# A change to a kernel

A Trainium2 kernel in Tile for eight cores. Each change is traced through the code before it is run; then its result is given, and at the end why.

## The inputs

From the reference program:

~~~python
D_MODEL = 1024
BATCH = 1
SEQ = 512
DEPTH = 2
N_EVEN = (DEPTH + 1) // 2
N_ODD = DEPTH // 2
NORM_EPS = 1e-6
D_FF = 4 * D_MODEL
LRU_WIDTH = D_MODEL // 2
LRU_BLOCKS = 8
LRU_BLOCK = LRU_WIDTH // LRU_BLOCKS
CONV_WIDTH = 4
LRU_C = 8.0
RWKV_WIDTH = D_MODEL // 2
RWKV_HEAD = 64
RWKV_HEADS = RWKV_WIDTH // RWKV_HEAD
DECAY_LORA = 64
AAA_LORA = 64
GATE_LORA = 128
RWKV_LN_EPS = 64e-5
RWKV_COLS = 3 * RWKV_WIDTH + DECAY_LORA + AAA_LORA + GATE_LORA
AB_IN = 2 * LRU_WIDTH + RWKV_COLS
RET_HEADS = 4
RET_QK = D_MODEL
RET_V = 2 * D_MODEL
RET_DK = RET_QK // RET_HEADS
RET_DV = RET_V // RET_HEADS
RET_CHUNK = 128
RET_EPS = 1e-6
ROPE_BASE = 10000.0
RET_IN = 2 * RET_QK + 2 * RET_V
kernel_name = "hybrid_rglru_rwkv7_retention_trunk"
~~~

The reference program's inputs, by name, type and shape, before any split over the cores:

~~~text
x: bfloat16 [1, 512, 1024]
norm_mix_pre: bfloat16 [2, 1024]
norm_mix_post: bfloat16 [2, 1024]
norm_ffn_pre: bfloat16 [2, 1024]
norm_ffn_post: bfloat16 [2, 1024]
ffn_w_in: bfloat16 [2, 1024, 4096]
ffn_w_out: bfloat16 [2, 4096, 1024]
ab_w_in: bfloat16 [1, 1024, 2816]
ab_w_out: bfloat16 [1, 1024, 1024]
lru_conv_w: bfloat16 [1, 4, 512]
lru_conv_b: bfloat16 [1, 512]
lru_wa: bfloat16 [1, 8, 64, 64]
lru_ba: bfloat16 [1, 512]
lru_wx: bfloat16 [1, 8, 64, 64]
lru_bx: bfloat16 [1, 512]
lru_lambda: bfloat16 [1, 512]
rwkv_mu: bfloat16 [1, 1792]
rwkv_w0: bfloat16 [1, 512]
rwkv_w2: bfloat16 [1, 64, 512]
rwkv_a0: bfloat16 [1, 512]
rwkv_a2: bfloat16 [1, 64, 512]
rwkv_g2: bfloat16 [1, 128, 512]
rwkv_k_k: bfloat16 [1, 512]
rwkv_k_a: bfloat16 [1, 512]
rwkv_r_k: bfloat16 [1, 512]
rwkv_ln_w: bfloat16 [1, 512]
rwkv_ln_b: bfloat16 [1, 512]
ret_w_in: bfloat16 [1, 1024, 6144]
ret_w_out: bfloat16 [1, 2048, 1024]
~~~

## The kernel

This version passes the check below. Parts that the changes do not touch are left out, as marked.

~~~python
import numpy as np
import concourse.bass as bass
from concourse import mybir
AF = mybir.ActivationFunctionType
OP = mybir.AluOpType
BF = mybir.dt.bfloat16
F32 = mybir.dt.float32
AX = mybir.AxisListType
RG = [list(range(8))]
ALL = ("core_a", "core_b", "hbm")
try:
    import ml_dtypes
    NPBF = ml_dtypes.bfloat16
except ImportError:
    import jax.numpy as _jnp
    NPBF = _jnp.bfloat16
def input_shard_spec():
    v = (None, ALL)
    return {
        "x": (None, ALL, None),
        "ffn_w_in": (None, None, ALL),
        "ffn_w_out": (None, ALL, None),
# ... lines 23 to 61 left out
def kernel(tc, ins, outs):
    nc = tc.nc
    out = outs[0]
    V, S, G, PE = nc.vector, nc.scalar, nc.gpsimd, nc.tensor
# ... lines 66 to 70 left out
    with tc.sbuf_pool(name="sb", bufs=1) as pool, tc.psum_pool(name="ps", bufs=8) as pp:
# ... lines 72 to 74 left out
        def T(shape, dt=F32, tag=None, bufs=1, main=False):
            cnt[0] += 1
            n = tag or ("t%d" % cnt[0])
            return (pool if main else cur[0]).tile(list(shape), dt, name="%s_%d" % (n, cnt[0]), tag=n, bufs=bufs)
        def P(shape=(128, 512), dt=F32):
            cnt[0] += 1
            return pp.tile(list(shape), dt, name="p%d" % cnt[0], tag="ps")
        pid = nc.sync.partition_id()
        def table(name):
            tc.keep_in_program_order(nc.scalar.preload_act_table_set(name))
        LNEXP, TANH = "natural_log_exp_and_others", "exp_and_others"
        def a2a(dst, src):
            with tc.collective(replica_groups=RG, shared_outs=[dst], sems=1) as co:
                (recv,) = co.sems
                inc = co.remote_dma_broadcast_einops(dst, src, remote_sem=recv, rearrange="R P S F -> S P R F")
                co.wait_inc(recv, inc, acquire=[dst])
        def allgather(*pairs):
            dsts = [d for d, _ in pairs]
            with tc.collective(replica_groups=RG, shared_outs=dsts, sems=len(pairs)) as co:
                incs = [co.remote_dma_broadcast_einops(d, s, remote_sem=sem, repeat="R P F -> S P R F")
                        for (d, s), sem in zip(pairs, co.sems)]
                for d, sem, inc in zip(dsts, co.sems, incs):
                    co.wait_inc(sem, inc, acquire=[d])
        class Exchange:
            def __init__(self, dsts):
                self.dsts = dsts
                self.cm = tc.collective(replica_groups=RG, shared_outs=dsts, sems=len(dsts))
                self.co = self.cm.__enter__()
                self.sems = list(self.co.sems)
                self.inc = {}
            def a2a(self, i, src):
                self.inc[i] = self.co.remote_dma_broadcast_einops(self.dsts[i], src, remote_sem=self.sems[i], rearrange="R P S F -> S P R F")
            def ag(self, i, src):
                self.inc[i] = self.co.remote_dma_broadcast_einops(self.dsts[i], src, remote_sem=self.sems[i], repeat="R P F -> S P R F")
            def wait(self):
                for i, inc in self.inc.items():
                    self.co.wait_inc(self.sems[i], inc, acquire=[self.dsts[i]])
                self.cm.__exit__(None, None, None)
        def flat(ap):
            return ap.rearrange("p k t -> p (k t)")
        def bc(g, n):
            return g.unsqueeze(2).to_broadcast([128, g.shape[1], n])
        def rowb(r, k):
            return r.unsqueeze(1).to_broadcast([128, k, r.shape[1]])
# ... lines 119 to 122 left out
        MUS, MUI, MLS = cst[:, 0:128], cst[:, 128:256], cst[:, 256:384]
        EYE, NEYE, BLK = cst[:, 384:512], cst[:, 512:640], cst[:, 640:768]
        SHUP, SHDN = cst[:, 768:896], cst[:, 896:1024]
        CEN = cst[:, 1024:1152]
# ... lines 127 to 135 left out
        names = ["rwkv_w0", "rwkv_a0", "rwkv_k_k", "rwkv_k_a", "rwkv_r_k", "lru_ba", "lru_bx", "lru_lambda", "lru_conv_b"]
        W0, A0, KK, KA, RK, BA, BX, LAM, CB, CW = range(10)
        MR, MK, MV, MDW, MDG = 13, 14, 15, 16, 17
        g2 = T([128, 64], BF)
        lnwb = T([128, 2, 64], BF)
        def load_w(o, base):
            nc.sync.dma_start(out=abw[:, :, o:o + 64], in_=wsrc[:, :, bass.ds(pid * 64 + base, 64)])
        nc.sync.dma_start(out=xo[:], in_=ins["x"][0, :, :])
        table(LNEXP)
        nc.sync.dma_start(out=EYE, in_=cst_d[:, 384:512])
        nc.sync.dma_start(out=gr0[:], in_=ins["norm_mix_pre"][:, :].rearrange("l (k p) -> (l k) p", p=128))
        nc.sync.dma_start(out=abw[:, :, 320:576], in_=wsrc[:, :, 2560:2816])
# ... lines 148 to 158 left out
        def load_rest():
            for j, base in ((2, 512), (0, 1024), (1, 2048)):
                nc.sync.dma_start(out=abw2[:, :, j, :], in_=wsrc[:, :, bass.ds(pid * 64 + base, 64)])
            nc.sync.dma_start(out=cst[:, 512:1152], in_=cst_d[:, 512:1152])
            nc.sync.dma_start(out=cst[:, 0:384], in_=cst_d[:, 0:384])
            for j, n in enumerate(["norm_mix_post", "norm_ffn_pre", "norm_ffn_post"]):
                nc.sync.dma_start(out=gr[j * 16:(j + 1) * 16, :], in_=ins[n][:, :].rearrange("l (k p) -> (l k) p", p=128))
            nc.sync.dma_start(out=g2[:], in_=ins["rwkv_g2"][0, :, :])
            nc.sync.dma_start(out=lnwb[:, 0, :], in_=ins["rwkv_ln_w"][0:1, :].partition_broadcast(128))
            nc.sync.dma_start(out=lnwb[:, 1, :], in_=ins["rwkv_ln_b"][0:1, :].partition_broadcast(128))
        abo = T([128, 8, 1024], BF, main=True)
        fi, fo = [], []
        for l in range(2):
            a = T([128, 8, 512], BF, main=True)
            b = T([128, 4, 1024], BF, main=True)
            fi.append(a)
            fo.append(b)
        rw = T([128, 8, 4, 256], BF, main=True)
        rot = T([128, 2, 512], BF, main=True)
        dmk = T([128, 3, 256], BF, main=True)
        ro = T([128, 16, 1024], BF, main=True)
        def load_in(l):
            nc.sync.dma_start(out=fi[l][:], in_=ins["ffn_w_in"][l, :, :].rearrange("(k p) c -> p k c", p=128))
        def load_out(l):
            nc.sync.dma_start(out=fo[l][:], in_=ins["ffn_w_out"][l, :, :].rearrange("(k p) c -> p k c", p=128))
        def load_ro(j):
            rosrc = ins["ret_w_out"][0, :, :].rearrange("(k p) c -> p k c", p=128)
            nc.sync.dma_start(out=ro[:, j * 4:(j + 1) * 4, :], in_=rosrc[:, j * 4:(j + 1) * 4, :])
# ... lines 187 to 206 left out
        def warm(n, w=512):
            pw_ = P()
            for i in range(n):
                PE.matmul(pw_[:, 0:w], ones[:], wones[:, 0:w], start=True, stop=True)
# ... lines 211 to 223 left out
        X = Exchange([xa[0][:].rearrange("p r k t -> p r (k t)"), la[:].rearrange("p r a t -> p r (a t)"), xa[1][:].rearrange("p r k t -> p r (k t)")])
# ... lines 225 to 229 left out
        V.tensor_tensor(ss[:, 2:3], ss[:, 0:1], ss[:, 1:2], OP.add)
        act(ss[:, 3:4], ss[:, 2:3], AF.Ln, scale=1.0 / 1024, bias=EPS[0:64])
        act(ss[:, 3:4], ss[:, 3:4], AF.Exp, scale=-0.5)
        dgl = T([64, 64], BF)
        V.tensor_scalar(dgl[:], EYE[0:64, 0:64], ss[:, 3:4], None, OP.mult)
        pxo = P((128, 8, 64), BF)
        for kt in range(8):
            PE.transpose(pxo[:, kt, :], xo[:, kt * 128:(kt + 1) * 128], EYE[0:64, 0:64])
        pg = P((128, 128), BF)
        PE.transpose(pg[:, 0:16], gr0[:], EYE[0:16, 0:16])
        gv = T([128, 4, 2, 8], main=True)
        gvf = gv[:].rearrange("p a l k -> p (a l k)")
# ... lines 242 to 244 left out
        for kt in range(8):
            i, o = ((0, kt) if kt < 4 else (1 + (kt - 4) // 2, kt % 2))
            PE.matmul(px[i][:, o, :], xo[:, kt * 128:(kt + 1) * 128], dgl[:], start=(o == 0), stop=True, skip_group_check=True)
        V.tensor_tensor(xn[:, 0:4, :], px[0][:], bc(gv[:, 0, 0, 0:4], 64), OP.mult)
        X.ag(0, flat(xn[:, 0:4, :]))
        V.tensor_tensor(xn[:, 4:6, :], px[1][:], bc(gv[:, 0, 0, 4:6], 64), OP.mult)
        for kt in (6, 7):
            act(xn[:, kt, :], px[2][:, kt - 6, :], AF.Copy, scale=gv[:, 0, 0, kt:kt + 1])
        warm(4, 128)
        plo = P((128, 2, 64))
        lo = T([128, 2, 64], BF)
        for a_ in range(2):
            for kt in range(8):
                PE.matmul(plo[:, a_, :], abw[:, kt, 320 + a_ * 128:448 + a_ * 128], xn[:, kt, :], start=(a_ == 0 and kt == 0), stop=(kt == 7), skip_group_check=True)
        V.tensor_copy(lo[:], plo[:])
        X.ag(1, lo[:].rearrange("p a t -> p (a t)"))
        X.ag(2, flat(xn[:, 4:8, :]))
        act(h[:], pxo[:], AF.Copy)
        X.wait()
        G.tensor_copy(abw2[0:1, 0, :, 0:1], la[0:1, 0, 0, 0:3].unsqueeze(2))
# ... lines 265 to 267 left out
        for hh in range(2):
# ... lines 269 to 274 left out
        for hh in range(2):
            PE.matmul(pv[hh * 64:hh * 64 + 64, :], vr[:], EYE[0:32, 0:32], start=True, stop=False, skip_group_check=True)
        PE.matmul(pv[:, MDW:MDW + 2], vdg[:], EYE[0:2, 0:2], start=False, stop=True, skip_group_check=True)
        vec = T([128, 32])
        V.tensor_copy(vec[:], pv[:])
        def vc(i):
            return vec[:, i:i + 1]
        om = T([128, 8])
        V.tensor_scalar(om[:, 0:5], vec[:, MR:MR + 5], -1.0, 1.0, OP.mult, OP.add)
        hv = T([128, 8])
        V.tensor_scalar(hv[:], vec[:, 0:8], 0.5, None, OP.mult)
        okh = T([128, 1])
        V.tensor_scalar(okh[:], vc(KA), -0.5, 1.0, OP.mult, OP.add)
        lm = T([128, 4])
        act(lm[:, 0:1], vc(LAM), AF.Abs)
        act(lm[:, 1:2], lm[:, 0:1], AF.Exp, scale=-1.0)
        act(lm[:, 2:3], lm[:, 1:2], AF.Ln, bias=1.0)
        V.tensor_scalar(lm[:, 3:4], vc(LAM), -1.0, 0.0, OP.mult, OP.max)
        cc = T([128, 2])
# ... lines 294 to 298 left out
        def group(col, halo, part=None, ps=None):
            ps = ps or P()
            for kt in (range(8) if part is None else range(part * 4, part * 4 + 4)):
                w = abw2[:, kt, col, :] if col < 3 else abw[:, kt, col:col + 64]
                xk = xa[kt // 4][:, :, kt % 4, :]
                for hh in range(2):
                    PE.matmul(ps[hh * 64:hh * 64 + 64, 3:259].rearrange("p (r t) -> p r t", r=4), w, xk[:, hh * 4:hh * 4 + 4, :],
                              start=(kt == 0), stop=(kt == 7), skip_group_check=True)
                if halo:
                    PE.matmul(ps[64:128, 3 - halo:3], w, xk[:, 3, 64 - halo:64], start=False, stop=(kt == 7), skip_group_check=True)
            if halo and part != 0:
                PE.matmul(ps[0:64, 3 - halo:3], w, z3[:, 0:halo], start=False, stop=True, skip_group_check=True)
            return ps
        def mix(ps, mi, dt=F32):
            t1 = T([128, 256], tag="mixt", bufs=3)
            act(t1[:], ps[:, 3:259], AF.Copy, scale=om[:, mi - MR:mi - MR + 1])
            o = T([128, 256], dt)
            V.scalar_tensor_tensor(o[:], ps[:, 2:258], vc(mi), t1[:], OP.mult, OP.add)
            return o
        def mix_lo(a_, mi, E):
            o = T([128, 8, 64], BF)
            c = la[:, :, a_, :]
            if a_ == 0:
                V.tensor_scalar(o[:], c, om[:, mi - MR:mi - MR + 1], None, OP.mult)
            else:
                act(o[:], c, AF.Copy, scale=om[:, mi - MR:mi - MR + 1])
            E.scalar_tensor_tensor(o[:, :, 1:64], c[:, :, 0:63], vc(mi), o[:, :, 1:64], OP.mult, OP.add)
            E.scalar_tensor_tensor(o[:, 1:8, 0], c[:, 0:7, 63], vc(mi), o[:, 1:8, 0], OP.mult, OP.add)
            return o[:].rearrange("p r t -> p (r t)")
        def half_mm(wi, rhs):
            ps = P()
            for hh in range(2):
                hs = slice(hh * 64, hh * 64 + 64)
                PE.matmul(ps[hs, 0:256], w2[hs, wi, :], rhs[hs, :], start=True, stop=True)
            return ps
        def lora_mm(wi, rows, rhs):
            ps = P()
            for hh in range(2):
                PE.matmul(ps[hh * 64:hh * 64 + 64, 0:256], w2[rows, wi, :], rhs[:, hh * 256:hh * 256 + 256], start=True, stop=True)
            return ps
        def t2(ap):
            return ap.rearrange("p (j t) -> p j t", j=2)
        order.__exit__(None, None, None)
        order = tc.manual_schedule(engines={mybir.EngineType.SP, mybir.EngineType.Activation, mybir.EngineType.PE, mybir.EngineType.DVE})
        order.__enter__()
        def dup(src):
            ps = P((128, 128))
            for hh in range(2):
                PE.matmul(ps[hh * 64:hh * 64 + 64, :], EYE[0:64, 0:64], src[:].rearrange("p a c -> p (a c)"), start=True, stop=True)
            return ps
        w2 = T([128, 4, 64], BF)
        ax_ps = group(192, 3, 0)
        dwa = mix_lo(0, MDW, V)
        tdw = T([64, 512], BF)
        dgt = [T([128, 8, 64], BF) for _ in range(2)]
        cg = la[:, :, 1, :]
        act(dgt[0][:], cg, AF.Copy, scale=om[:, MDG - MR:MDG - MR + 1])
        act(tdw[:], dwa[0:64], AF.Tanh)
        act(dgt[1][:], cg, AF.Copy, scale=vc(MDG))
        G.tensor_tensor(dgt[0][:, :, 1:64], dgt[0][:, :, 1:64], dgt[1][:, :, 0:63], OP.add)
        G.tensor_tensor(dgt[0][:, 1:8, 0], dgt[0][:, 1:8, 0], dgt[1][:, 0:7, 63], OP.add)
        dg = dgt[0][:].rearrange("p r t -> p (r t)")
        pw2 = dup(w2h)
        V.tensor_copy(w2[:, 0:2].rearrange("p a c -> p (a c)"), pw2[:])
        group(192, 3, 1, ax_ps)
        k_ps = group(64, 1, 0)
        pw = lora_mm(0, slice(0, 64), tdw)
        pa = lora_mm(1, slice(64, 128), dwa[64:128])
        lw = T([128, 256])
        act(lw[:], pw[:, 0:256], AF.Tanh, scale=0.5, bias=hv[:, W0:W0 + 1])
        cva = [T([128, 256]) for _ in range(4)]
        def conv(j):
            V.scalar_tensor_tensor(cva[j + 1][:], ax_ps[:, j:j + 256], vc(CW + j), cva[j][:], OP.mult, OP.add)
        V.tensor_scalar(cva[0][:], ax_ps[:, 3:259], vc(CW + 3), vc(CB), OP.mult, OP.add)
        conv(0)
        conv(1)
        group(64, 1, 1, k_ps)
        def mix_copy(ps, mi):
            t1 = T([128, 256], tag="mixt", bufs=3)
            act(t1[:], ps[:, 3:259], AF.Copy, scale=om[:, mi - MR:mi - MR + 1])
            return t1
        def mix_add(ps, mi, t1, dt=F32):
            o = T([128, 256], dt)
            V.scalar_tensor_tensor(o[:], ps[:, 2:258], vc(mi), t1[:], OP.mult, OP.add)
            return o
        k1 = mix_copy(k_ps, MK)
        th = T([128, 256])
        act(th[:], pa[:, 0:256], AF.Tanh, scale=0.5, bias=hv[:, A0:A0 + 1])
        act(dg, dg, AF.Tanh, scale=0.5)
        ce = -0.5 * float(np.exp(-0.5))
        V.tensor_scalar(lw[:], lw[:], ce, ce, OP.mult, OP.add)
        L = T([128, 256])
        V.tensor_tensor_scan(L[:], onesf[:], lw[:], 0.0, OP.mult, OP.add)
        L4 = L[:].rearrange("p (q t) -> p q t", t=64)
        Lm = T([128, 4])
        V.tensor_copy(Lm[:], L4[:, :, 32:33].rearrange("p q o -> p (q o)"))
        Lr = T([128, 256])
        V.tensor_tensor(Lr[:].rearrange("p (q t) -> p q t", t=64), L4, Lm[:].unsqueeze(2).to_broadcast([128, 4, 64]), OP.subtract)
        kp1 = T([128, 256])
        G.tensor_scalar(kp1[:], th[:], hv[:, KA:KA + 1], okh[:], OP.mult, OP.add)
        Lx = T([128, 256])
        G.tensor_tensor(Lx[:], Lr[:], lw[:], OP.subtract)
        conv(2)
        cvb = T([128, 256], BF)
        V.tensor_copy(cvb[:], cva[3][:])
        ag_ps = group(2, 0)
        pw2 = dup(w2x)
        r_ps = group(0, 1)
        v_ps = group(1, 1)
        agx, ag2 = T([128, 256]), T([128, 256])
        act(agx[:], ag_ps[:, 3:259], AF.Copy)
        act(ag2[:], ag_ps[:, 3:259], AF.Square)
        act(w2[:, 2:4].rearrange("p a c -> p (a c)"), pw2[:], AF.Copy)
        r1 = mix_copy(r_ps, MR)
        G.tensor_scalar(ag2[:], ag2[:], 0.044715, 1.0, OP.mult, OP.add)
        G.tensor_tensor(ag2[:], ag2[:], agx[:], OP.mult)
        eP, eN, eX = T([128, 256]), T([128, 256]), T([128, 256])
        act(eN[:], Lr[:], AF.Exp, scale=-1.0)
        act(eP[:], Lr[:], AF.Exp)
        act(eX[:], Lx[:], AF.Exp)
        v1 = mix_copy(v_ps, MV)
        kx = mix_add(k_ps, MK, k1)
        pr = half_mm(2, cvb)
        pi = half_mm(3, cvb)
        Tr, Ti, T2 = T([128, 256]), T([128, 256]), T([128, 256])
        act(Tr[:], pr[:, 0:256], AF.Tanh, scale=0.5, bias=hv[:, BA:BA + 1])
        kk2 = T([128, 256], BF)
        act(kk2[:], kx[:], AF.Square, scale=vc(KK))
        act(T2[:], Tr[:], AF.Tanh, scale=cc[:, 0:1], bias=cc[:, 0:1])
        act(Ti[:], pi[:, 0:256], AF.Tanh, scale=0.5, bias=hv[:, BX:BX + 1])
        pk = P()
        PE.matmul(pk[:, 0:256], BLK, kk2[:], start=True, stop=True)
        rx = mix_add(r_ps, MR, r1)
        bf_ = T([128, 256])
        V.scalar_tensor_tensor(bf_[:], th[:], 1.0, kx[:], OP.add, OP.mult)
        kp = T([128, 256])
        V.tensor_tensor(kp[:], kp1[:], kx[:], OP.mult)
        kt_ = T([128, 256], BF)
        V.tensor_tensor(kt_[:], kp[:], eN[:], OP.mult)
        ZR = T([128, 2, 2, 128], BF)
        V.tensor_tensor(ZR[:, :, 1, :], t2(rx[:]), t2(eP[:]), OP.mult)
        V.scalar_tensor_tensor(bf_[:], bf_[:], hv[:, KK:KK + 1], eN[:], OP.mult, OP.mult)
        agt = T([128, 256])
        act(agt[:], ag2[:], AF.Tanh, scale=0.7978845608028654)
        table(LNEXP)
        kn = T([128, 256])
        V.tensor_scalar(kn[:], pk[:, 0:256], 1e-24, None, OP.max)
        act(kn[:], kn[:], AF.Ln, scale=float(2.0 ** 30))
        act(kn[:], kn[:], AF.Exp, scale=-0.5, bias=C15)
        sdg = T([128, 512], BF)
        G.tensor_scalar(sdg[:], dg, 0.5, 0.5, OP.mult, OP.add)
        zf = T([128, 256])
        V.scalar_tensor_tensor(zf[:], kx[:], vc(KK), eX[:], OP.mult, OP.mult)
        vx = mix_add(v_ps, MV, v1, BF)
        pg = P((128, 128), BF)
        PE.transpose(pg[:, 0:48], gr[:], EYE[0:48, 0:48])
        V.tensor_copy(gvf[:, 16:64], pg[:, 0:48])
        rkb = T([128, 256], BF)
        V.scalar_tensor_tensor(rkb[:], rx[:], vc(RK), kp[:], OP.mult, OP.mult)
        iu = T([128, 256])
        V.scalar_tensor_tensor(iu[:], Ti[:], 1.0, cva[3][:], OP.add, OP.mult)
        gel = T([128, 256])
        V.scalar_tensor_tensor(gel[:], agt[:], 1.0, agx[:], OP.add, OP.mult)
        bt = T([128, 256], BF)
        V.tensor_tensor(bt[:], bf_[:], kn[:], OP.mult)
        V.tensor_tensor(ZR[:, :, 0, :], t2(zf[:]), t2(kn[:]), OP.mult)
        la, lb = T([128, 256]), T([128, 256])
        pt = P((128, 3, 2, 128), BF)
        def tok_t(n, src):
            for j in range(2):
                PE.transpose(pt[:, n, j, :], src[:, j * 128:(j + 1) * 128], EYE)
        warm(10, 128)
        psv = P((128, 2, 128))
        for j in range(2):
            PE.matmul(psv[:, j, :], vx[:, j * 128:(j + 1) * 128], CEN, start=True, stop=True)
        tok = T([128, 4, 2, 2, 64], BF)
        act(tok[:, 3].rearrange("p b c d -> p b (c d)"), psv[:], AF.Copy)
        tok_t(0, vx)
        tok_t(2, kt_)
        warm(12, 128)
        MLB = MLS.unsqueeze(1).to_broadcast([128, 2, 128])
        BT = T([128, 2, 2, 2, 128], BF)
        KT = T([128, 2, 2, 2, 128], BF)
        A0_ = T([128, 2, 2, 128], BF)
        psB, psK, psA = [P((128, 2, 2, 128)) for _ in range(2)], [P((128, 2, 2, 128)) for _ in range(2)], [P((128, 2, 128)) for _ in range(2)]
        def pair_mm(dst, lhs, rhs):
            for j in range(2):
                for hh in range(2):
                    hs = slice(hh * 64, hh * 64 + 64)
                    js = slice(j * 128, j * 128 + 128)
                    PE.matmul(dst[hh][:, j], lhs(hs, js, j), rhs(hs, js, j), start=True, stop=True)
        pair_mm(psB, lambda hs, js, j: bt[hs, js], lambda hs, js, j: ZR[hs, j, :, :])
        pair_mm(psA, lambda hs, js, j: ZR[hs, j, 0, :], lambda hs, js, j: bt[hs, js])
        pair_mm(psK, lambda hs, js, j: kt_[hs, js], lambda hs, js, j: ZR[hs, j, :, :])
        tok_t(1, bt)
        MUB = MUS.unsqueeze(1).to_broadcast([128, 2, 128])
        MIB = MUI.unsqueeze(1).to_broadcast([128, 2, 128])
        for hh in range(2):
            V.tensor_tensor(BT[:, hh, :, 0, :], psB[hh][:, :, 0, :], MUB, OP.mult)
            V.tensor_tensor(A0_[:, hh], psA[hh][:], MLB, OP.mult)
        for hh in range(2):
            V.tensor_tensor(KT[:, hh, :, 0, :], psK[hh][:, :, 0, :], MUB, OP.mult)
        raw = T([128, 2, 2, 2, 128], BF)
        for hh in range(2):
            act(raw[:, 0, hh], psB[hh][:, :, 1, :], AF.Copy)
        for hh in range(2):
            V.tensor_copy(raw[:, 1, hh], psK[hh][:, :, 1, :])
        psX = [P((128, 2, 128)) for _ in range(2)]
        X = [T([128, 2, 128], BF, tag="X%d" % hh, bufs=2) for hh in range(2)]
        A = {(hh, j): (BT[:, hh, j, 0, :], A0_[:, hh, j]) for hh in range(2) for j in range(2)}
        levels = [A]
        def square(p, order_, engines):
            if len(levels) < p + 2:
                levels.append({})
            for hh, j in order_:
                at, an = levels[p][hh, j]
                pn = P((128, 2, 128))
                n = 2 if p < 4 else 1
                PE.matmul(pn[:, 0, :], an, at, start=True, stop=True)
                if n == 2:
                    PE.matmul(pn[:, 1, :], at, an, start=True, stop=True)
                t = T([128, 2, 128], BF, tag="pow%d%d" % (hh, j), bufs=3)
                if engines[hh, j]:
                    act(t[:, 0:n], pn[:, 0:n], AF.Copy)
                else:
                    V.tensor_copy(t[:, 0:n], pn[:, 0:n])
                levels[p + 1][hh, j] = (t[:, 0, :], t[:, 1, :])
        def evac_x(hh, on_act=True):
            t = T([128, 2, 128], BF, tag="X%d" % hh, bufs=2)
            if on_act:
                act(t[:], psX[hh][:], AF.Copy)
            else:
                V.tensor_copy(t[:], psX[hh][:])
            X[hh] = t
        def apply(p):
            for hh in range(2):
                for j in range(2):
                    PE.matmul(psX[hh][:, j, :], levels[p][hh, j][0], X[hh][:, j], start=False, stop=True, skip_group_check=True)
        X = [None, None]
        HJ = [(0, 0), (0, 1), (1, 0), (1, 1)]
        HJ2 = [(0, 1), (0, 0), (1, 1), (1, 0)]
        on_hh = {k: k[0] == 0 for k in HJ}
        on_j = {k: k[1] == 0 for k in HJ}
        for hh in range(2):
            hs = slice(hh * 64, hh * 64 + 64)
            for j in range(2):
                PE.matmul(psX[hh][:, j, 0:64], ZR[hs, j, 0, :], NEYE[hs, hh * 64:hh * 64 + 64], start=(j == 0), stop=True, skip_group_check=True)
        square(0, HJ, on_j)
        warm(4, 128)
        for hh in range(2):
            for j in range(2):
                PE.matmul(psX[hh][:, j, 64:128], KT[:, hh, j, 0, :], tok[:, 3, j, hh, :], start=False, stop=True, skip_group_check=True)
        act(la[:], T2[:], AF.Ln, scale=2.0, bias=TINY)
        act(lb[:], T2[:], AF.Ln, bias=1.0)
        G.tensor_tensor(la[:], la[:], lb[:], OP.subtract)
        square(1, HJ[0:2], on_j)
        evac_x(0)
        square(1, HJ[2:4], on_j)
        evac_x(1)
        V.tensor_copy(tok[:, 0:3].rearrange("p a b c d -> p (a b c d)"), pt[:].rearrange("p a b c -> p (a b c)"))
        G.tensor_tensor(BT[:, 0, :, 1, :], raw[:, 0, 0], MIB, OP.mult)
        G.tensor_tensor(BT[:, 1, :, 1, :], raw[:, 0, 1], MIB, OP.mult)
        apply(0)
        psg = P((128, 2, 2, 64))
        for hh in range(2):
            for j in range(2):
                PE.matmul(psg[:, hh, j, :], sdg[:, hh * 256 + j * 128:hh * 256 + (j + 1) * 128], g2[:], start=True, stop=True)
        evac_x(0)
        evac_x(1)
        psb = P((128, 2, 2))
        for j in range(2):
            PE.matmul(psb[:, j, :], rkb[:, j * 128:(j + 1) * 128], BLK[:, 0:128:64], start=True, stop=True)
        square(2, HJ2, on_j)
        bon = T([128, 2, 2])
        V.tensor_copy(bon[:], psb[:])
        bv = T([128, 2, 2, 64])
        G.tensor_tensor(bv[:], tok[:, 0].rearrange("p j h c -> p h j c"),
                        bon[:].rearrange("p j h -> p h j").unsqueeze(3).to_broadcast([128, 2, 2, 64]), OP.mult)
        G.tensor_tensor(bv[:].rearrange("p h j c -> p (h j) c"), bv[:].rearrange("p h j c -> p (h j) c"),
                        lnwb[:, 1, :].unsqueeze(1).to_broadcast([128, 4, 64]), OP.add)
        act(la[:], la[:], AF.Exp, scale=0.5, bias=LQ)
        aL = T([128, 256])
        act(aL[:], Tr[:], AF.Exp, scale=cc[:, 1:2], bias=cc[:, 1:2])
        dr = T([128, 256])
        G.tensor_tensor(dr[:], la[:], iu[:], OP.mult)
        D = T([128, 4])
        dd = T([128, 4])
        V.tensor_tensor(dd[:, 1:4], Lm[:, 1:4], Lm[:, 0:3], OP.subtract)
        le = T([128, 2], F32)
        V.tensor_tensor(le[:, 0:1], L[:, 255:256], Lm[:, 3:4], OP.subtract)
        leh = T([128, 2], BF)
        V.tensor_copy(leh[:, 0:1], le[:, 0:1])
        V.tensor_tensor(le[:, 1:2], le[:, 0:1], leh[:, 0:1], OP.subtract)
        V.tensor_copy(leh[:, 1:2], le[:, 1:2])
        apply(1)
        warm(6, 128)
        G.tensor_tensor(KT[:, 0, :, 1, :], raw[:, 1, 0], MIB, OP.mult)
        G.tensor_tensor(KT[:, 1, :, 1, :], raw[:, 1, 1], MIB, OP.mult)
        evac_x(0)
        evac_x(1, False)
        pl = P()
        PE.matmul(pl[:, 0:1], SHUP, leh[:, 0:1], start=True, stop=False)
        PE.matmul(pl[:, 0:1], SHUP, leh[:, 1:2], start=False, stop=True)
        square(3, HJ2, on_j)
        V.tensor_tensor(dd[:, 0:1], pl[:, 0:1], Lm[:, 0:1], OP.add)
        act(D[:], dd[:], AF.Exp)
# ... lines 605 to 609 left out
        evac_x(1)
        square(4, HJ2, on_j)
        hl = T([128, 256])
        V.tensor_tensor_scan(hl[0:64, :], aL[0:64, :], dr[0:64, :], 0.0, OP.mult, OP.add)
# ... lines 614 to 627 left out
        def chunk(c):
            ch = c % 2
            return c // 4, (c // 2) % 2, ch, slice(ch * 64, ch * 64 + 64), slice((c // 4) * 64, (c // 4) * 64 + 64)
        def pre_n(c):
            hh, j, ch, ts_, sh = chunk(c)
            d = c + 1
            new = (ch, d // 4) not in fresh
            fresh.add((ch, d // 4))
            PE.matmul(psN[ch][chunk(d)[4], d % 4, :], tok[ts_, 2, j, hh, :], tok[ts_, 3, j, hh, :], start=new, stop=False, skip_group_check=True)
        def pre_m(c):
            hh, j, ch, ts_, sh = chunk(c)
            PE.matmul(psM[ch][sh, c % 4, :], EYE[ts_, ts_], EYE[ts_, ts_], start=(c in (1, 2, 4, 5)), stop=False, skip_group_check=True)
        def pre_y(hh, j):
            PE.matmul(psY[hh, j], KT[:, hh, j, 1, :], tok[:, 3, j, hh, :], start=(hh, j) != (0, 1), stop=False, skip_group_check=True)
        evac_x(0)
        evac_x(1)
# ... lines 644 to 661 left out
        def jc(ap):
            return ap.rearrange("p j (c t) -> p j c t", c=2)
        G.tensor_tensor(jc(rD[:]), jc(ZR[:, :, 1, :]), D[:].rearrange("p (j c) -> p j c", c=2).unsqueeze(3).to_broadcast([128, 2, 2, 64]), OP.mult)
        for c in range(1, 7):
            pre_m(c)
# ... lines 667 to 671 left out
        MT = T([128, 4, 64], BF)
        St = T([128, 4, 64], BF)
        def map_n(c):
            hh, j, ch, ts_, sh = chunk(c)
            d = c + 1
            PE.matmul(psN[ch][chunk(d)[4], d % 4, :], tok[ts_, 1, j, hh, :], X[hh][ts_, j, 64:128], start=False, stop=(c == 0), skip_group_check=True)
        def map_m(c):
            hh, j, ch, ts_, sh = chunk(c)
            PE.matmul(psM[ch][sh, c % 4, :], X[hh][ts_, j, 0:64], tok[ts_, 1, j, hh, :], start=False, stop=True, skip_group_check=True)
        def mt(*cs):
            for c in cs:
                hh, j, ch, ts_, sh = chunk(c)
                V.tensor_scalar(MT[sh, c % 4, :], psM[ch][sh, c % 4, :], D[sh, c % 4:c % 4 + 1], None, OP.mult)
        def step(c):
            hh, j, ch, ts_, sh = chunk(c)
            dh, d = chunk(c + 1)[4], c + 1
            if c > 0:
                PE.matmul(psN[ch][dh, d % 4, :], MT[sh, c % 4, :], St[sh, c % 4, :], start=False, stop=True, skip_group_check=True)
            act(St[dh, d % 4, :], psN[ch][dh, d % 4, :], AF.Copy)
        psE = P((128, 2, 128))
        ET = T([128, 2, 128], BF)
        def e_mm():
            for j in range(2):
                for hh in range(2):
                    hs = slice(hh * 64, hh * 64 + 64)
                    PE.matmul(psE[hs, j, :], X[hh][:, j, 0:64], BT[:, hh, j, 1, :], start=True, stop=True)
        def e_out():
            for q in (1, 2, 3, 0):
                ts_ = slice((q % 2) * 64, (q % 2) * 64 + 64)
                V.scalar_tensor_tensor(ET[:, q // 2, ts_], psE[:, q // 2, ts_], D[:, q:q + 1], rD[:, q // 2, ts_], OP.mult, OP.add)
        def y_mm(hh, j):
            PE.matmul(psY[hh, j], BT[:, hh, j, 1, :], X[hh][:, j, 64:128], start=False, stop=True, skip_group_check=True)
        def state_y(c):
            hh, j, ch, ts_, hs = chunk(c)
            PE.matmul(psY[hh, j][ts_, :], ET[hs, j, ts_], St[hs, c % 4, :], start=False, stop=True, skip_group_check=True)
        yv = T([128, 2, 2])
        ysq = T([128, 2, 2, 64])
        yt = T([128, 2, 2, 64], BF)
        def fin_sq(hh, j):
            act(ysq[:, hh, j, :], psY[hh, j], AF.Square, accum_out=yv[:, hh, j:j + 1])
        def fin_n(hh, j0, j1):
            act(yv[:, hh, j0:j1], yv[:, hh, j0:j1], AF.Ln, scale=1.0 / 64, bias=LNEPS)
            act(yv[:, hh, j0:j1], yv[:, hh, j0:j1], AF.Exp, scale=-0.5)
            for j in range(j0, j1):
                V.scalar_tensor_tensor(yt[:, hh, j, :], psY[hh, j], yv[:, hh, j:j + 1], gw[:, hh, j, :], OP.mult, OP.mult)
        def gb_mm(ps, hh, js):
            for i, j in enumerate(js):
                PE.matmul(ps[64:128, i * 128:(i + 1) * 128], gb[:, hh, j, :], EYE, start=(i == 0), stop=False, skip_group_check=True)
        def fin_t(ps, hh, js):
            n = len(js) * 128
            for i, j in enumerate(js):
                PE.matmul(ps[64:128, i * 128:(i + 1) * 128], yt[:, hh, j, :], EYE, start=False, stop=True, skip_group_check=True)
            c0 = hh * 256 + js[0] * 128
            V.tensor_copy(p0f[64:128, c0:c0 + n], ps[64:128, 0:n])
# ... lines 726 to 772 left out
        fin_sq(1, 0)
        act(p0f[0:64, 256:512], psh[0:64, 0:256], AF.Copy)
        gb_mm(pyt[2], 1, (1,))
        warm(3, 128)
# ... lines 777 to 784 left out
        HV = [slice(0, 4), slice(4, 8)]
        HT = [slice(0, 32), slice(32, 64)]
        def hg_old(g):
            o = T([128, 8, 64], F32, tag="hgo", bufs=1)
            G.tensor_tensor(o[:], h[:], bc(g, 64), OP.mult)
            return o
        def rstd(ps, w, sl=None):
            r = T([128, w], F32, tag="r%d" % w, bufs=2)
            act(r[:], ps, AF.Ln, scale=1.0 / 1024, bias=EPS)
            act(r[:], r[:], AF.Exp, scale=-0.5)
            return r
        def post_send(pm, gpost, l, hgo, hgt=None):
# ... lines 797 to 808 left out
            for q in range(2):
# ... lines 810 to 812 left out
                d = T([128, 8, 8, 32], BF, tag="hT%d" % q, bufs=2)
                hT.append(d)
                pairs.append((d[:].rearrange("p r k t -> p r (k t)"), flat(hg[:])))
            allgather(*pairs)
            for q in range(2):
                t = T([128, 4, 64], F32, tag="pt", bufs=2)
                V.tensor_tensor(t[:], pm[q][:], bc(gpost[:, HV[q]], 64), OP.mult)
                V.tensor_tensor(t[:], t[:], rowb(r[:], 4), OP.mult)
                V.tensor_tensor(h[:, HV[q], :], h[:, HV[q], :], t[:], OP.add)
            return hT
        def to_rows(a):
            pf = P((128, 256))
            for k in range(8):
                PE.matmul(pf[(k // 2) * 32:(k // 2) * 32 + 32, (k % 2) * 128:(k % 2) * 128 + 128], a[:, k, :], EYE,
                          start=(k % 2 == 0), stop=True, skip_group_check=True, tile_position=(0, (k // 2) * 32))
            return pf
        class FFN:
            def __init__(self, l, hT):
                self.l, self.hT = l, hT
                self.hid = [T([128, 4, 256], BF, tag="hid%d" % q) for q in range(2)]
                self.pm = [None, None]
                self.rc = [[], []]
            def inp(self, q, mts, late=False):
                for mt in mts:
                    pb = P((128, 256))
                    for kt in range(8):
                        PE.matmul(pb[:].rearrange("p (r t) -> p r t", r=8), fi[self.l][:, kt, mt * 128:(mt + 1) * 128], self.hT[q][:, :, kt, :],
                                  start=(kt == 0), stop=(kt == 7))
                    rl = T([128, 256], BF, tag="rl", bufs=2)
                    act(rl[:], pb[:], AF.Relu)
                    if late:
                        return lambda: V.tensor_tensor(self.hid[q][:, mt, :], rl[:], rl[:], OP.mult)
                    V.tensor_tensor(self.hid[q][:, mt, :], rl[:], rl[:], OP.mult)
            def squares(self):
                self.hsq = [T([128, 4, 64], BF, tag="sq%d" % q, bufs=2) for q in range(2)]
                for q in range(2):
                    act(self.hsq[q][:], h[:, HV[q], :], AF.Square)
            def epsrow(self):
                ps = P((128, 64))
                for q in range(2):
                    for k in range(4):
                        PE.matmul(ps[:], ones[:], self.hsq[q][:, k, :], start=(q == 0 and k == 0), stop=(q == 1 and k == 3))
                ex = T([1, 64], F32, tag="ex", bufs=2)
                V.tensor_scalar(ex[:], ps[0:1, :], 1.0 / 1024, 1e-6, OP.mult, OP.add)
                V.scalar_tensor_tensor(ex[:], ex[:], 1024e-6, ex[:], OP.mult, OP.mult)
                self.ex = T([1, 2, 64], BF, tag="exs", bufs=2)
                V.tensor_copy(self.ex[:, 0, :], ex[:])
                V.tensor_tensor(self.ex[:, 1, :], ex[:], self.ex[:, 0, :], OP.subtract)
            def out(self, q, pairs, sends=None):
                l, hid = self.l, self.hid[q]
                for pr_ in pairs:
# ... lines 864 to 866 left out
                    for kt in range(4):
                        for c in range(2):
                            ct = pr_ * 2 + c
                            PE.matmul(po[:, c, :], fo[l][:, kt, ct * 128:(ct + 1) * 128], hid[:, kt, :],
                                      start=(kt == 0 and c == 0), stop=(kt == 3), skip_group_check=True)
                    src = po[:].rearrange("p c (s t) -> p c s t", s=8)
                    dst = self.pay[:, :, (pr_ % 2) * 2:(pr_ % 2) * 2 + 2, :].rearrange("p s c t -> p c s t")
                    if pr_ % 2 == 0:
                        act(dst, src, AF.Copy)
                    else:
                        V.tensor_copy(dst, src)
                        src = self.pay[:].rearrange("p s c t -> p s (c t)")
                        if sends is None:
                            rc = T([128, 8, 4, 32], BF, tag="rcv%d%d" % (q, pr_ // 2))
                            a2a(rc[:].rearrange("p r c t -> p r (c t)"), src)
                            self.rc[q].append(rc)
                        else:
                            sends(pr_ // 2, src)
            def exchange(self, *extra):
                self.rc[1] = [T([128, 8, 4, 32], BF, tag="rcv1%d" % i) for i in range(2)]
                return Exchange([rc[:].rearrange("p r c t -> p r (c t)") for rc in self.rc[1]] + list(extra))
            def sum(self, q):
                pm = P((128, 8, 32))
                for i, rc in enumerate(self.rc[q]):
                    for rr in range(8):
                        PE.matmul(pm[:, HV[i], :], EYE, rc[:, rr, :, :], start=(i == 0 and rr == 0), stop=(rr == 7), skip_group_check=True)
                self.pm[q] = pm
            def reduce(self, q, i):
                if i == 0:
                    self.pm[q] = T([128, 8, 32], F32, tag="pmr", bufs=1)
                V.tensor_reduce(self.pm[q][:, HV[i], :].rearrange("p c t -> p (c t)"),
                                self.rc[q][i][:].rearrange("p r c t -> p (c t) r"), axis=AX.X, op=OP.add)
            def sq1_res(self, q, gpost, gnext):
                gg = T([128, 8], F32, tag="gg", bufs=2)
                V.tensor_tensor(gg[:], gpost, gnext, OP.mult)
                self.s1 = T([128, 8, 32], BF, tag="s1", bufs=2)
                act(self.s1[:], self.pm[q][:], AF.Square)
                self.tg = T([128, 8, 32], F32, tag="ptg", bufs=1)
                V.tensor_tensor(self.tg[:], self.pm[q][:], bc(gg[:], 32), OP.mult)
                self.t = T([128, 8, 32], F32, tag="pt", bufs=2)
                V.tensor_tensor(self.t[:], self.pm[q][:], bc(gpost, 32), OP.mult)
            def res_send(self, q, r, old):
                hg = T([128, 8, 32], BF, tag="hg%d" % q, bufs=2)
                V.tensor_tensor(self.tg[:], self.tg[:], rowb(r[:], 8), OP.mult)
                V.tensor_tensor(hg[:], self.tg[:], old[:, :, HT[q]], OP.add)
                return hg
            def res(self, q, r):
                V.tensor_tensor(self.t[:], self.t[:], rowb(r[:], 8), OP.mult)
                V.tensor_tensor(h[:, :, HT[q]], h[:, :, HT[q]], self.t[:], OP.add)
                s2 = T([128, 8, 32], BF, tag="s1", bufs=2)
                act(s2[:], h[:, :, HT[q]], AF.Square)
                return s2
            def sq1_rows(self, q, gpost):
                self.s1 = T([128, 8, 32], BF, tag="s1", bufs=2)
                act(self.s1[:], self.pm[q][:], AF.Square)
                self.t = T([128, 8, 32], BF, tag="ptb", bufs=2)
                V.tensor_tensor(self.t[:], self.pm[q][:], bc(gpost, 32), OP.mult)
            def rows(self, q, hrow):
                ps = self.ms(q)
                pt = to_rows(self.t[:])
                r = T([128, 1], F32, tag="rw1", bufs=2)
                jk = T([128, 32], F32, tag="jkr", bufs=2)
                V.scalar_tensor_tensor(jk[:], ps[:], 1.0, eye4[:], OP.mult, OP.mult, accum_out=r[:])
                act(r[:], r[:], AF.Ln, scale=1.0 / 1024)
                act(r[:], r[:], AF.Exp, scale=-0.5)
                of = T([128, 256], BF, tag="of%d" % q)
                V.scalar_tensor_tensor(of[:], pt[:], r[:], hrow[:], OP.mult, OP.add)
                return of
            def rms(self, q):
                ps = self.ms(q)
                r = T([128, 32], F32, tag="r32", bufs=2)
                act(r[:], ps[:], AF.Ln, scale=1.0 / 1024)
                act(r[:], r[:], AF.Exp, scale=-0.5)
                return r
            def ms(self, q):
                ps = P((128, 32))
                for i in range(2):
                    PE.matmul(ps[:], ones[0:1, :], self.ex[:, i, HT[q]], start=(i == 0), stop=False)
                for k in range(8):
                    PE.matmul(ps[:], ones[:], self.s1[:, k, :], start=False, stop=(k == 7))
                return ps
        def ret_r(s2):
            ps = P((128, 32))
            for k in range(8):
                PE.matmul(ps[:], ones[:], s2[:, k, :], start=(k == 0), stop=(k == 7))
            return rstd(ps[:], 32)
        def recv_h(q):
            return T([128, 8, 8, 32], BF, tag="hT%d" % q, bufs=2)
        def rkt(d):
            return d[:].rearrange("p r k t -> p r (k t)")
# ... lines 957 to 967 left out
        for ct in range(8):
            for r in range(8):
                PE.matmul(pm0[ct // 4][:, ct % 4, :], abo[:, r, ct * 128:(ct + 1) * 128], rc0[:, r, :], start=(ct % 4 == 0 and r == 0), stop=(r == 7), skip_group_check=True)
        V.tensor_copy(fi[1][0:1, 0, 0:1], rc0[0:1, 0, 0:1])
        load_in(1)
# ... lines 973 to 976 left out
        F = FFN(0, hT)
# ... lines 978 to 997 left out
        X = F.exchange(rkt(hT1[0]), rr[0][:])
# ... lines 999 to 1008 left out
        def feat(w, q, pm=None, ts=(0, 1)):
            pm = pm or P((128, 2, 256))
            for t in ts:
                for kt in range(8):
                    PE.matmul(pm[:, t, :].rearrange("p (r t) -> p r t", r=8), rw[:, kt, w, t * 128:(t + 1) * 128], hT1[q][:, :, kt, :],
                              start=(kt == 0 and t == 0), stop=(kt == 7), skip_group_check=True)
            return pm
        cr = [T([128, 2, 256], BF) for _ in range(2)]
        rcol = [T([128, 2]) for _ in range(2)]
        def norms(q):
            G.tensor_tensor(cr[q][:], rot[:, :, q * 256:q * 256 + 256], rowb(rr[q][:].rearrange("p r t -> p (r t)"), 2), OP.mult)
        def cols(q):
            for g in range(2):
                jk = T([128, 128], BF, tag="jk", bufs=1)
                V.scalar_tensor_tensor(jk[:], rr[q][:, g * 4:g * 4 + 4, :].rearrange("p r t -> p (r t)"), 1.0, EYE, OP.mult, OP.mult, accum_out=rcol[q][:, g:g + 1])
        def rot_copy(pm):
            s = T([128, 2, 256], BF, tag="rs", bufs=2)
            act(s[:], pm[:], AF.Copy)
            return s
        def rotary(s, q, o):
            rotary2(rotary1(s, q), q, o)
        def rotary1(s, q):
            cs = slice(q * 256, q * 256 + 256)
            cosb, sinb = cr[q][:, 0, :], cr[q][:, 1, :]
            mc = T([128, 2, 256], BF, tag="rmc", bufs=1)
            ms = T([128, 2, 256], BF, tag="rms", bufs=1)
            V.tensor_tensor(mc[:], s[:], rowb(cosb, 2), OP.mult)
            V.tensor_tensor(ms[:], s[:], rowb(sinb, 2), OP.mult)
            return mc, ms
        def rotary2(mcs, q, o):
            cs = slice(q * 256, q * 256 + 256)
            mc, ms = mcs
            V.tensor_tensor(o[:, 0, cs], mc[:, 0, :], ms[:, 1, :], OP.subtract)
            V.tensor_tensor(o[:, 1, cs], mc[:, 1, :], ms[:, 0, :], OP.add)
        def vfeat(q, pv_, g):
            for kt in range(8):
                for u in range(4):
                    PE.matmul(pv_[u * 32:u * 32 + 32, g, :], hT1[q][:, g * 4 + u, kt, :], rw[:, kt, 2, :], start=(kt == 0), stop=(kt == 7),
                              skip_group_check=True, tile_position=(0, u * 32))
        def gate(pm, q):
            cs = slice(q * 256, q * 256 + 256)
            gn = T([128, 2, 256], F32, tag="gn", bufs=1)
            V.tensor_tensor(gn[:], pm[:], rowb(rr[q][:].rearrange("p r t -> p (r t)"), 2), OP.mult)
            tg = T([128, 2, 256], F32, tag="tg", bufs=1)
            act(tg[:], gn[:], AF.Tanh, scale=0.5)
            V.scalar_tensor_tensor(sg[:, :, cs], tg[:], 1.0, gn[:], OP.add, OP.mult)
        def vcopy(q, pv_):
            for g in range(2):
                act(vt[:, q, g], pv_[:, g, :], AF.Copy, scale=rcol[q][:, g:g + 1])
        norms(0)
        F.reduce(1, 0)
# ... lines 1060 to 1069 left out
        X = Exchange([rkt(hT1[1]), rr[1][:]])
# ... lines 1071 to 1102 left out
        def own(ap, g):
            return ap.rearrange("p (h o) -> p h o", h=2)[:, :, g * 128:(g + 1) * 128]
        blocks = [(0, 0), (1, 0), (0, 1), (1, 1)]
        st = T([128, 4, 512], BF)
        for b, (hj, gj) in enumerate(blocks):
            pss = P()
            js = slice(hj * 256 + gj * 128, hj * 256 + gj * 128 + 128)
            n = 512 if gj == 0 else 256
            for t in range(2):
# ... lines 1112 to 1117 left out
        pst = [P((128, 256)) for _ in range(2)]
        def hv(ap):
            return ap.rearrange("p (h o) -> p h o", h=2)
        def grp(ap, g):
            return ap.rearrange("p (h r t) -> p r h t", h=2, r=8)[:, g * 4:g * 4 + 4]
        def y_out(g):
            for t in range(2):
                act(own(ysqb[:, t, :], g), hv(pys[g][t][:]), AF.Square)
                V.tensor_tensor(pay1[:, g * 4:g * 4 + 4, t], pys[g][t][:].rearrange("p (h r t) -> p r h t", h=2, r=4), grp(sg[:, t, :], g), OP.mult)
        for b, (hj, gj) in enumerate(blocks):
            for g in range(gj, 2):
                rhs = own(st[:, b, :], g) if gj == 0 else hv(st[:, b, 0:256])
                for t in range(2):
                    PE.matmul(hv(pys[g][t][:]), vt[:, hj, gj, t * 128:(t + 1) * 128], rhs, start=(b == 0), stop=(b == 1 + 2 * g))
                if b == 1 and g == 0:
                    y_out(0)
        y_out(1)
        for g in range(2):
            for t in range(2):
                PE.matmul(pst[g][:].rearrange("p (h o) -> p h o", h=2), ones[:], own(ysqb[:, t, :], g), start=(t == 0), stop=(t == 1), skip_group_check=True)
            act(pay1[:, g * 4:g * 4 + 4, 2], pst[g][:].rearrange("p (h r t) -> p r h t", h=2, r=4), AF.Copy)
        rc1 = T([128, 8, 3, 64], BF)
        a2a(rc1[:].rearrange("p r d t -> p r (d t)"), pay1[:].rearrange("p s d h t -> p s (d h t)"))
# ... lines 1141 to 1144 left out
        for hp in range(2):
            hs = slice(hp * 2, hp * 2 + 2)
            V.tensor_tensor(rs[:, hs], rc1h[:, hs, 0, 2, :], rc1h[:, hs, 1, 2, :], OP.add)
            act(rs[:, hs], rs[:, hs], AF.Ln, scale=1.0 / 512, bias=EPS)
            act(rs[:, hs], rs[:, hs], AF.Exp, scale=-0.5, bias=LH)
        for hp in range(2):
            hs = slice(hp * 2, hp * 2 + 2)
            for u in range(2):
                V.tensor_tensor(yn[:, hs, u], rc1h[:, hs, u, 0:2, :], rs[:, hs, :].unsqueeze(2).to_broadcast([128, 2, 2, 64]), OP.mult)
        pm1 = [P((128, 4, 64)) for _ in range(2)]
        for ks_ in ([0, 1, 4, 5], [2, 3, 6, 7], range(8, 16)):
            for ct in range(8):
                for kt in ks_:
                    PE.matmul(pm1[ct // 4][:, ct % 4, :], ro[:, kt, ct * 128:(ct + 1) * 128], yn[:, kt // 4, (kt // 2) % 2, kt % 2, :],
                              start=(kt == 0 and ct % 4 == 0), stop=(kt == 15), skip_group_check=True)
        hT = post_send(pm1, gv[:, 1, 1, :], 1, hgo)
        warm(10)
        F = FFN(1, hT)
# ... lines 1163 to 1176 left out
        def h_rows(q):
            ph = to_rows(hb[:, :, HT[q]])
            o = T([128, 256], F32, tag="hr%d" % q)
            act(o[:], ph[:], AF.Copy)
            return o
        outv = out[0].rearrange("(r h t) (k c) -> h k t r c", h=2, t=32, k=4)
        og = [T([128, 8, 256], BF, tag="og%d" % q) for q in range(2)]
        def store(q, ks_):
            for k in ks_:
                nc.sync.dma_start(out=outv[q, k], in_=og[q][k * 32:k * 32 + 32, :, :])
        X = F.exchange(og[0][0:64], og[0][64:128])
# ... lines 1188 to 1200 left out
        Y = Exchange([og[1][0:64], og[1][64:128]])
# ... lines 1202 to 1208 left out
~~~

## The check

Each version is built for the chip and then run in the instruction-level simulator with its race detector on. The run must end, and the outputs must be finite and agree with the reference within bounds. A version can fail by a data race, a semaphore race, a deadlock, NaN or inf, wrong values, a read of memory that it has not written, or a refusal by the build. The simulator fills memory that was never written with NaN and refuses most reads of bytes that still belong to an earlier tile. Tile gives a tile its slot at its first write; tiles of one tag take their slots in the order in which the code first writes them, while other ready work may be reordered; a deadlock over slots is found when the kernel is built.

## Change 1, to the kernel above

~~~diff
--- before.py
+++ after.py
@@ -403,12 +403,18 @@
         V.tensor_copy(cvb[:], cva[3][:])
         ag_ps = group(2, 0)
         pw2 = dup(w2x)
+        act(w2[:, 2:4].rearrange("p a c -> p (a c)"), pw2[:], AF.Copy)
         r_ps = group(0, 1)
+        pri = P()
+        for i in range(2):
+            for hh in range(2):
+                hs = slice(hh * 64, hh * 64 + 64)
+                PE.matmul(pri[hs, i * 256:i * 256 + 256], w2[hs, 2 + i, :], cvb[hs, :], start=(i == 0), stop=True, skip_group_check=True)
+        pr, pi = pri[:, 0:256], pri[:, 256:512]
         v_ps = group(1, 1)
         agx, ag2 = T([128, 256]), T([128, 256])
         act(agx[:], ag_ps[:, 3:259], AF.Copy)
         act(ag2[:], ag_ps[:, 3:259], AF.Square)
-        act(w2[:, 2:4].rearrange("p a c -> p (a c)"), pw2[:], AF.Copy)
         r1 = mix_copy(r_ps, MR)
         G.tensor_scalar(ag2[:], ag2[:], 0.044715, 1.0, OP.mult, OP.add)
         G.tensor_tensor(ag2[:], ag2[:], agx[:], OP.mult)
@@ -418,14 +424,12 @@
         act(eX[:], Lx[:], AF.Exp)
         v1 = mix_copy(v_ps, MV)
         kx = mix_add(k_ps, MK, k1)
-        pr = half_mm(2, cvb)
-        pi = half_mm(3, cvb)
         Tr, Ti, T2 = T([128, 256]), T([128, 256]), T([128, 256])
-        act(Tr[:], pr[:, 0:256], AF.Tanh, scale=0.5, bias=hv[:, BA:BA + 1])
+        act(Tr[:], pr, AF.Tanh, scale=0.5, bias=hv[:, BA:BA + 1])
         kk2 = T([128, 256], BF)
         act(kk2[:], kx[:], AF.Square, scale=vc(KK))
         act(T2[:], Tr[:], AF.Tanh, scale=cc[:, 0:1], bias=cc[:, 0:1])
-        act(Ti[:], pi[:, 0:256], AF.Tanh, scale=0.5, bias=hv[:, BX:BX + 1])
+        act(Ti[:], pi, AF.Tanh, scale=0.5, bias=hv[:, BX:BX + 1])
         pk = P()
         PE.matmul(pk[:, 0:256], BLK, kk2[:], start=True, stop=True)
         rx = mix_add(r_ps, MR, r1)
@@ -463,18 +467,19 @@
         V.tensor_tensor(bt[:], bf_[:], kn[:], OP.mult)
         V.tensor_tensor(ZR[:, :, 0, :], t2(zf[:]), t2(kn[:]), OP.mult)
         la, lb = T([128, 256]), T([128, 256])
-        pt = P((128, 3, 2, 128), BF)
+        pt = [P((128, 2, 2, 128), BF)]
         def tok_t(n, src):
             for j in range(2):
-                PE.transpose(pt[:, n, j, :], src[:, j * 128:(j + 1) * 128], EYE)
+                PE.transpose(pt[-1][:, n, j, :], src[:, j * 128:(j + 1) * 128], EYE)
         warm(10, 128)
         psv = P((128, 2, 128))
         for j in range(2):
             PE.matmul(psv[:, j, :], vx[:, j * 128:(j + 1) * 128], CEN, start=True, stop=True)
         tok = T([128, 4, 2, 2, 64], BF)
         act(tok[:, 3].rearrange("p b c d -> p b (c d)"), psv[:], AF.Copy)
+        V.tensor_copy(tok[:, 0:3:2].rearrange("p a b c d -> p a (b c d)"), pt[0][:].rearrange("p a b c -> p a (b c)"))
         tok_t(0, vx)
-        tok_t(2, kt_)
+        tok_t(1, kt_)
         warm(12, 128)
         MLB = MLS.unsqueeze(1).to_broadcast([128, 2, 128])
         BT = T([128, 2, 2, 2, 128], BF)
@@ -490,19 +495,14 @@
         pair_mm(psB, lambda hs, js, j: bt[hs, js], lambda hs, js, j: ZR[hs, j, :, :])
         pair_mm(psA, lambda hs, js, j: ZR[hs, j, 0, :], lambda hs, js, j: bt[hs, js])
         pair_mm(psK, lambda hs, js, j: kt_[hs, js], lambda hs, js, j: ZR[hs, j, :, :])
-        tok_t(1, bt)
         MUB = MUS.unsqueeze(1).to_broadcast([128, 2, 128])
         MIB = MUI.unsqueeze(1).to_broadcast([128, 2, 128])
         for hh in range(2):
             V.tensor_tensor(BT[:, hh, :, 0, :], psB[hh][:, :, 0, :], MUB, OP.mult)
             V.tensor_tensor(A0_[:, hh], psA[hh][:], MLB, OP.mult)
-        for hh in range(2):
-            V.tensor_tensor(KT[:, hh, :, 0, :], psK[hh][:, :, 0, :], MUB, OP.mult)
         raw = T([128, 2, 2, 2, 128], BF)
         for hh in range(2):
             act(raw[:, 0, hh], psB[hh][:, :, 1, :], AF.Copy)
-        for hh in range(2):
-            V.tensor_copy(raw[:, 1, hh], psK[hh][:, :, 1, :])
         psX = [P((128, 2, 128)) for _ in range(2)]
         X = [T([128, 2, 128], BF, tag="X%d" % hh, bufs=2) for hh in range(2)]
         A = {(hh, j): (BT[:, hh, j, 0, :], A0_[:, hh, j]) for hh in range(2) for j in range(2)}
@@ -543,7 +543,12 @@
             hs = slice(hh * 64, hh * 64 + 64)
             for j in range(2):
                 PE.matmul(psX[hh][:, j, 0:64], ZR[hs, j, 0, :], NEYE[hs, hh * 64:hh * 64 + 64], start=(j == 0), stop=True, skip_group_check=True)
-        square(0, HJ, on_j)
+        square(0, HJ[0:2], on_j)
+        V.tensor_tensor(KT[:, 0, :, 0, :], psK[0][:, :, 0, :], MUB, OP.mult)
+        square(0, HJ[2:4], on_j)
+        V.tensor_tensor(KT[:, 1, :, 0, :], psK[1][:, :, 0, :], MUB, OP.mult)
+        for hh in range(2):
+            V.tensor_copy(raw[:, 1, hh], psK[hh][:, :, 1, :])
         warm(4, 128)
         for hh in range(2):
             for j in range(2):
@@ -555,7 +560,9 @@
         evac_x(0)
         square(1, HJ[2:4], on_j)
         evac_x(1)
-        V.tensor_copy(tok[:, 0:3].rearrange("p a b c d -> p (a b c d)"), pt[:].rearrange("p a b c -> p (a b c)"))
+        pt.append(P((128, 1, 2, 128), BF))
+        tok_t(0, bt)
+        V.tensor_copy(tok[:, 1].rearrange("p b c d -> p (b c d)"), pt[1][:, 0].rearrange("p b c -> p (b c)"))
         G.tensor_tensor(BT[:, 0, :, 1, :], raw[:, 0, 0], MIB, OP.mult)
         G.tensor_tensor(BT[:, 1, :, 1, :], raw[:, 0, 1], MIB, OP.mult)
         apply(0)
~~~

### Trace

1. The diff, hunk by hunk.
   - Hunk 1: the `w2[:, 2:4]` evacuation of `pw2` moves up. `pr`/`pi` become halves of one PSUM tile `pri`, written by four matmuls between the `r_ps` and `v_ps` groups.
   - Hunk 2: both `half_mm` calls go, and two activations read the slices `pr`, `pi`.
   - Hunk 3: `pt` becomes a list whose first tile is (128, 2, 2, 128) BF. `tok_t` writes `pt[-1]`. A new `V.tensor_copy` moves `pt[0]` into `tok[:, 0:3:2]`. `kt_` goes to index 1.
   - Hunk 4: `tok_t(1, bt)`, the two `KT[:, hh, :, 0, :]` products and the two `raw[:, 1, hh]` copies leave this place.
   - Hunk 5: `square(0, HJ, on_j)` is split, and the KT products and raw copies return around its halves.
   - Hunk 6: a second `pt` tile is appended, filled by `tok_t(0, bt)` and copied to `tok[:, 1]`. The old three-part copy is gone.

2. Hunk 1, `w2`. `pw2 = dup(w2x)` writes all 128 partitions, columns 0:128, and the ACT copy follows it directly. The matmuls read `w2[hs, 2 + i, :]` and `cvb[hs, :]`. `cvb` is written by `V.tensor_copy(cvb[:], cva[3][:])` just above. Both producers precede the readers in trace order, so Tile records read-after-write edges. The ACT copy needs only the dup matmuls, which come earlier on PE, so no cycle arises.

3. Hunk 1, accumulation bits in `pri`. Trips run (i, hh) = (0,0), (0,1), (1,0), (1,1).
   - (0,0): partitions 0:64, columns 0:256, start. It clears quadrants 0 and 1 of the bank and writes.
   - (0,1): partitions 64:128, start. It clears quadrants 2 and 3 only.
   - (1,0) and (1,1): columns 256:512, no start. Do they add to stale data? The Trainium skill's PSUM page says `first_mm` clears bits over the whole 2 KiB bank on the quadrants written, and a matmul without it overwrites where the bit is clear. Columns 256:512 are clear, so both overwrite.
   - Size is 512 fp32, exactly one bank. `pr` feeds `Tr` and `pi` feeds `Ti`, with indices 2 and 3 as in the old `half_mm(2, ...)` and `half_mm(3, ...)`.

4. Hunk 1, slots. With `bufs=8`, around `v_ps` the live PSUM tiles are `k_ps`, `ag_ps`, `r_ps`, `pri`, `v_ps`, and possibly `pw2` or `ax_ps` while their last readers finish. That is seven at most. `pri` replaces two later tiles by one. ACT drains `ag_ps` with `agx`/`ag2`, and neither waits for a later tile. The hunk closes.

5. Hunk 3, the order of `pt[0]` accesses. In written order:
   - `pt = [P((128, 2, 2, 128), BF)]`: a symbolic tile, no write.
   - `def tok_t`: definition only.
   - `warm(10, 128)` and `psv` touch other tiles.
   - `act(tok[:, 3]..., psv[:], AF.Copy)`.
   - `V.tensor_copy(tok[:, 0:3:2]..., pt[0][:]...)`: reads `pt[0]`.
   - `tok_t(0, vx)`: writes `pt[0][:, 0, 0, :]` and `pt[0][:, 0, 1, :]`.
   - `tok_t(1, kt_)`: writes `pt[0][:, 1, 0, :]` and `pt[0][:, 1, 1, :]`.

   Is there any earlier writer of `pt[0]`? The tile is created five statements above, and between creation and the copy no line names `pt` except inside the body of `tok_t`, which has not been called. In the old code the copy stood after all three `tok_t` calls. So the copy reads 512 bf16 columns in which nothing has been written under that tile.

6. Could scheduling repair this? Dependencies are taken from trace order. The copy has no earlier write to depend on, and the transposes that follow become write-after-read successors of it. DVE is also among the engines of `tc.manual_schedule`, and the copy is written before the transposes. Nothing moves the read behind the writes; the recorded edges push the other way.

7. What does the read find? Tile gives a tile its slot at its first write, and the first write is the transpose after the copy. The read therefore precedes the tile's own allocation. If it resolves to the bytes of some `ps` slot, those belong to an earlier tile such as a `warm` or `pk` bank, or were never filled, and the simulator refuses one and has NaN in the other. An alternative is that the missing slot stops the build, or that the write-after-read edge and slot allocation wait on each other; the printed code does not settle which message comes.

8. Is the read harmless because something later rewrites `tok[:, 0]` and `tok[:, 2]`? The only later `pt` copy is `V.tensor_copy(tok[:, 1]..., pt[1][:, 0]...)`. `bv` reads `tok[:, 0]` and `pre_n` reads `tok[ts_, 2, j, hh, :]`. The transposed `vx` and `kt_` never reach `tok` in the printed lines, so even a read that went through would corrupt the state and bonus terms.

9. Shapes in the same copy. `tok[:, 0:3:2]` picks indices 0 and 2, giving (128, 2, 256); `pt[0]` regrouped is (128, 2, 256). PSUM source, SBUF destination, VectorE: legal. Only its position is at fault.

10. Hunks 4 and 5. `KT[:, hh, :, 0, :]` is first read by the `psX[hh][:, j, 64:128]` matmuls after `warm(4, 128)`; both products precede them. `raw[:, 1, hh]` is first read by the GpSimd products after `apply(1)`. Live PSUM in `square(0, ...)`: `pt[0]`, two `psK`, two `psX` make five, leaving three for rotating `pn` tiles once `psB` and `psA` drain; those drains are written earlier on DVE and ACT. Each `pn` is evacuated by ACT (j = 0) or DVE (j = 1) without needing a later tile, so the slots keep turning.

11. Hunk 6. `pt.append` precedes `tok_t(0, bt)`, so `pt[-1]` is the new tile with index 0 of one. Both transposes precede the copy into `tok[:, 1]`, and `tok[:, 1]` is read later, in `map_n` and `map_m`. Here the order is right, in contrast with step 5.

12. Weighing. One fault is certain on every schedule: the copy out of `pt[0]` stands ahead of the only two calls that write `pt[0]`. It is met first as a read of PSUM not yet written for that tile or still another tile's. Resulting NaN, a build refusal over a tile without a slot, or a slot deadlock rank behind. The `pri` merge and KT moves look sound. The forecast is failure by an unwritten or stale read.

Verdict before the run: it reads memory that it has not written, or goes out of bounds (chance of passing: 3 in 100).

### Result

The version read memory that it had not written, or went out of bounds.

~~~text
concourse.bass_interp.WorkerFailure: Worker process crashed during simulation: 1 (exit code 1), 2 (exit code 1), 3 (exit code 1), 4 (exit code 1), 5 (exit code 1), 6 (exit code 1), 7 (exit code 1), 8 (exit code 1)
Worker 1 raised RuntimeError: Attempt to read data for psum tensor p112_577 (id: 23) accessed memory that's potentially conflicting with
- p44_236 (line 81, id: 8)
- p77_433 (line 81, id: 16)
~~~

## Trying a fix

Steps 5 and 7 found it. Counting `cnt` through the printed creations makes p112_577 `pt[0]`, 35 after p77_433, `ag_ps`; p44_236 is an older `P()` tile (line 81). The copy must follow `tok_t(1, kt_)`, so that both transpose pairs have written its source.

~~~diff
--- before.py
+++ after.py
@@ -478,7 +478,7 @@
         tok = T([128, 4, 2, 2, 64], BF)
         act(tok[:, 3].rearrange("p b c d -> p b (c d)"), psv[:], AF.Copy)
-        V.tensor_copy(tok[:, 0:3:2].rearrange("p a b c d -> p a (b c d)"), pt[0][:].rearrange("p a b c -> p a (b c)"))
         tok_t(0, vx)
         tok_t(1, kt_)
+        V.tensor_copy(tok[:, 0:3:2].rearrange("p a b c d -> p a (b c d)"), pt[0][:].rearrange("p a b c -> p a (b c)"))
         warm(12, 128)
         MLB = MLS.unsqueeze(1).to_broadcast([128, 2, 128])
~~~

The four transposes now give `pt[0]` its slot and fill all 512 columns before the copy, which gains true edges on them. `vx` and `kt_` are written earlier on DVE, so no cycle arises. `pt[0]` is released before the `square` calls, where two `psK` and two `psX` leave four of eight slots. The split squares, the merged `pri` and the second `pt` tile were hidden until now; by the printed code each holds, and only left-out lines leave doubt. Chance of passing: 92 in 100.

The patched version passed the check.

The run confirms that the copy's place was the fault; no further fault showed behind it. The patch cures it: the copy now waits for the transposes of `vx` and `kt_`, and no order beyond that data dependence is added. Nothing of the change is given up. The `pri` merge, the split `square(0, ...)` and the second `pt` tile passed only together, so none is proven alone; the patched version was not run on a chip.

## Why change 1 failed

The rule comes from the check's text: Tile gives a tile its slot at its first write. Dependencies follow trace order, so a copy traced before the transposes has no writer to wait for. Before the change the copy stood after all three `tok_t` calls. The results would be wrong on a chip too (not run): the transposed `vx` and `kt_` never reach `tok[:, 0]` and `tok[:, 2]`, which `bv` and `pre_n` read.

The trace in hindsight. The forecast was right, and steps 5 to 7 decided it.

Step 5 miscounts: "The tile is created five statements above" should say seven (the definition of `tok_t`, `warm`, `psv`, its loop of matmuls, `tok` and the `act` stand between); the argument does not depend on it. Step 10's "Live PSUM in `square(0, ...)`: `pt[0]`, two `psK`, two `psX` make five" leaves out that `pt[0]` could already be released there, since its last accesses, the transposes, stand earlier; the count without it is four, which leaves four slots for the `pn` tiles.

The result settles step 7's doubt: the build let the kernel through, and the simulator refused the read as another tile's bytes. The sound verdict on `pri` and the KT moves is supported by the patched version, which keeps them and passes.

To carry over. When a change moves or splits a read of a tile, such as a copy out of PSUM, list the calls that write the bytes it reads and check that each one whose values it needs stands before the read in trace order; a helper's definition writes nothing.
